# A change to a kernel

A Trainium2 kernel in Tile. Each change is traced through the code before it is run; then its result is given, and at the end why.

## The inputs

From the reference program:

~~~python
D_MODEL = 1024
BATCH = 1
SEQ = 512
DEPTH = 2
HEAD_DIM = 64
EPS = 1e-6
N_BRANCH = 3
CONV_WIDTH = D_MODEL
CONV_KERNEL = 31
RET_HEADS = 4
RET_QK_DIM = D_MODEL // RET_HEADS
RET_V_DIM = 2 * RET_QK_DIM
RET_CHUNK = 128
RET_THETA = 10000.0
ATTN_HEADS = D_MODEL // HEAD_DIM
ATTN_KV_HEADS = 4
ATTN_WINDOW = 128
ATTN_BLOCK = 128
ROPE_THETA = 500000.0
ROPE_DIM = HEAD_DIM // 4
IN_SPLITS = (
    2 * CONV_WIDTH,
    CONV_WIDTH,
    RET_HEADS * RET_QK_DIM,
    RET_HEADS * RET_QK_DIM,
    RET_HEADS * RET_V_DIM,
    RET_HEADS * RET_V_DIM,
    ATTN_HEADS * HEAD_DIM,
    ATTN_KV_HEADS * HEAD_DIM,
    ATTN_KV_HEADS * HEAD_DIM,
    ATTN_HEADS * HEAD_DIM,
    N_BRANCH * D_MODEL,
)
IN_WIDTH = sum(IN_SPLITS)
DEPTH_2 = 1
CHUNK = 64
GM_BLOCK = 128
GM_GROUP_DIM = 128
GM_WIDTH = D_MODEL
GM_GROUPS = GM_WIDTH // GM_GROUP_DIM
HG_DK = 128
HG_DV = 128
HG_HEADS = D_MODEL // 128
HG_KWIDTH = HG_HEADS * HG_DK
HG_WIDTH = HG_HEADS * HG_DV
HG_CHUNK = 16
def setup_inputs(seed=0):
    out = dict(first_inputs(seed))
    for name, value in second_inputs(seed + 1).items():
        if name != "x":
            out[name + "_2"] = value
    return out
def setup_inputs(seed=0):
    import zlib
    import numpy as np
    out = dict(_drawn_inputs(seed))
    spreads = {}
    factors = {'conv_b': 3.066,
     'conv_ln_g': 5.144,
     'conv_ln_b': 5.909,
     'q_norm_g': 8.0,
     'k_norm_g': 8.0,
     'attn_sink': 8.0}
    for name, (base, spread) in spreads.items():
        noise = np.random.default_rng([zlib.crc32(name.encode()), seed]).standard_normal(out[name].shape)
        drawn = base * np.exp(spread * noise) if base else spread * noise
        out[name] = __import__('jax').numpy.asarray(drawn.astype(out[name].dtype))
    for name, factor in factors.items():
        out[name] = (out[name] * factor).astype(out[name].dtype)
    return out
~~~

## The kernel

This version passes the check below. Parts that the changes do not touch are left out, as marked.

~~~python
import math
from contextlib import ExitStack
import numpy as np
import concourse.bass as bass
import concourse.tile as tile
from concourse import mybir
from concourse._compat import with_exitstack
F32 = mybir.dt.float32
F32R = mybir.dt.float32r
I32 = mybir.dt.int32
AF = mybir.ActivationFunctionType
ALU = mybir.AluOpType
AX = mybir.AxisListType
PSUM = bass.MemoryType.PSUM
D = 1024
S = 512
KT = D // 128
NT = S // 128
DFF = 2816
FT = DFF // 128
NSLOT = 69
WB = 3
NBLOCKS = 3808 + 8 * FT + 32
NCHUNK = NBLOCKS // 8
O_GLU, O_CG, O_RQ, O_RK, O_RV, O_RG = 0, 2048, 3072, 4096, 5120, 7168
O_AQ, O_AK, O_AV, O_AG, O_GL = 9216, 10240, 10496, 10752, 11776
U2, V2, Q2, F2, I2, G2, GA2, GB2 = (1024 * i for i in range(8))
CK = {}
_c = 0
for _n, _w in (("ident", 128), ("cos", 512), ("sin", 512), ("diff", 896), ("amask", 384),
               ("acos", 64), ("asin", 64), ("m1", 128), ("m2", 128)):
    CK[_n] = (_c, _w)
    _c += _w
CK_W = _c
VK = {}
# ... lines 36 to 45 left out
VK_W = _c
ALPHA = 2.0 ** 0.25
ALL, HALVES = slice(0, 512), (slice(0, 256), slice(256, 512))
FULL_1, FULL_2 = 2, 3
MC = 6
C_OUT, C_V, C_O = 2 * 156 - 8, 2 * 156, 2 * 156 + 4 + 64 + 16
HOLD = set(range(C_OUT + FULL_1, C_OUT + 8)) | set(range(C_O + FULL_2, C_O + 8))
class Kern:
    def __init__(self, ctx, tc, ap):
        self.tc, self.nc, self.ap = tc, tc.nc, ap
        nc = self.nc
        self.V, self.A, self.T = nc.vector, nc.scalar, nc.tensor
        pool = lambda n, b, **k: ctx.enter_context(tc.tile_pool(name=n, bufs=b, **k))
        self.cp = pool("cp", 1)
        self.sp = pool("sp", NSLOT)
        self.rp = pool("rp", WB)
# ... lines 62 to 77 left out
    def nm(self, p):
        self.n += 1
        return f"{p}{self.n}"
    def slot(self, dt=F32):
        return self.sp.tile([128, 512], dt, tag="s", name=self.nm("s"))
    def small(self, shape, dt=F32, tag="m", bufs=3):
        return self.smp.tile(shape, dt, tag=f"{tag}{shape[1]}", name=self.nm("m"), bufs=bufs)
    def mm(self):
        return self.mmp.tile([128, 512], F32, tag="mm", name=self.nm("pm"))
    def acc(self):
        return self.acp.tile([128, 512], F32, tag="ac", name=self.nm("pa"))
    def misc(self):
        return self.mip.tile([128, 512], F32, tag="mi", name=self.nm("pi"))
    def ck(self, n):
        o, w = CK[n]
        return self.ckt[:, o:o + w]
    def vk(self, n, l=None):
        o, w = VK[(n, l) if l is not None else n]
        return self.vkt[:, o:o + w]
    def _load_raw(self):
        if self.nraw < NCHUNK:
            g = self.nraw
            t = self.rp.tile([128, 1024], F32, tag="raw", name=f"raw{g}")
            self.nc.sync.dma_start(t, self.ap["w"][g])
            self.raw[g] = t
            self.nraw += 1
    def _split_next(self):
# ... lines 105 to 107 left out
        while self.nraw <= c:
            self._load_raw()
        raw = self.raw.pop(c)
        if c in HOLD:
            parts = [self.split(raw[:, i * 512:i * 512 + 512]) for i in range(2)]
            self.hi[c], self.lo[c] = [x[0] for x in parts], [x[1] for x in parts]
        else:
            h = self.hp.tile([128, 1024], F32R, tag="hi", name=f"hi{c}")
            l = self.lp.tile([128, 1024], F32R, tag="lo", name=f"lo{c}")
            self.A.copy(h, raw)
            self.V.tensor_tensor(out=l, in0=raw, in1=h.bitcast(F32), op=ALU.subtract)
            self.hi[c], self.lo[c] = h, l
        self.nsplit += 1
# ... lines 121 to 134 left out
    def mm3(self, out, lh, ll, rh, rl, start, stop):
        T = self.T
        T.matmul(out, lhsT=lh, rhs=rh, start=start, stop=False)
        T.matmul(out, lhsT=lh, rhs=rl, start=False, stop=False)
        T.matmul(out, lhsT=ll, rhs=rh, start=False, stop=stop)
    def fm(self, key, cols, rhs, blocks=None, ts=None):
        ps = self.mm()
        if ts is not None:
            ps = ps[:, 0:ts.stop - ts.start]
        for k, (rh, rl) in enumerate(rhs):
            wh, wl = self.take(key, 128 * k, cols) if blocks is None else blocks[k]
            if ts is not None:
                rh, rl = rh[:, ts], rl[:, ts]
            self.mm3(ps, wh, wl, rh, rl, k == 0, k == len(rhs) - 1)
        return ps
    def tm(self, key, cols, h, halves=False):
        ps = [self.acc() for _ in range(NT)]
        for tiles in ((0, 1), (2, 3)) if halves else (range(NT),):
            for k in range(KT):
                wh, wl = self.take(key, 128 * k, cols, 512)
                hh, hl = h[k]
                for t in tiles:
                    ts = slice(t * 128, t * 128 + 128)
                    self.mm3(ps[t], hh[:, ts], hl[:, ts], wh, wl, k == 0, k == KT - 1)
                if k % 2 == 1 and (k < KT - 1 or 0 in tiles and halves):
                    yield None
        yield ps
    def split(self, src):
        h, l = self.slot(F32R), self.slot(F32R)
        self.A.copy(h, src)
        self.V.tensor_tensor(out=l, in0=src, in1=h.bitcast(F32), op=ALU.subtract)
        return h, l
    def tt(self, out, a, b, op):
        return self.V.tensor_tensor(out=out, in0=a, in1=b, op=op)
    def stt(self, out, a, s, b, op0, op1):
        self.V.scalar_tensor_tensor(out=out, in0=a, scalar=s, in1=b, op0=op0, op1=op1)
    def ts(self, out, a, s1, s2, op0, op1=None):
        if op1 is None:
            self.V.tensor_scalar(out=out, in0=a, scalar1=s1, scalar2=None, op0=op0)
        else:
            self.V.tensor_scalar(out=out, in0=a, scalar1=s1, scalar2=s2, op0=op0, op1=op1)
    def act(self, out, a, f, scale=1.0, bias=0.0, accum=None):
        kw = {} if accum is None else {"accum_out": accum}
        self.A.activation(out, a, f, bias=bias, scale=scale, **kw)
    def rsqrt(self, v, n):
        i = self.small([128, n], I32, tag="i")
        y = self.small([128, n])
        a = self.small([128, n])
        self.ts(i, v.bitcast(I32), 1, None, ALU.logical_shift_right)
        self.ts(y.bitcast(I32), i, -1.0, float(0x5F3759DF), ALU.mult, ALU.add)
        for _ in range(3):
            self.tt(a, y, y, ALU.mult)
            self.stt(a, a, -0.5, v, ALU.mult, ALU.mult)
            self.stt(y, a, 1.5, y, ALU.add, ALU.mult)
        return y
    def token_sums(self, t, ts=slice(0, S)):
        ps = self.misc()
        n = (ts.stop - ts.start) // 128
        for i in range(n):
            o = ts.start + i * 128
            self.T.matmul(ps[:, i:i + 1], lhsT=t[:, o:o + 128], rhs=self.ones[:, 0:1],
                          start=True, stop=True, skip_group_check=True)
        return ps[:, 0:n]
    def spread(self, r):
        n = r.shape[1]
        dg = self.slot()[:, 0:128 * n]
        self.tt(dg.rearrange("p (t m) -> p t m", t=n), self.ck("ident").unsqueeze(1).to_broadcast([128, n, 128]),
                r.unsqueeze(2).to_broadcast([128, n, 128]), ALU.mult)
        ps = self.misc()[:, 0:128 * n]
        self.T.matmul(ps, lhsT=self.ones, rhs=dg, start=True, stop=True)
        return ps
    def var_eps(self, src, n, scale, eps):
        v = self.small([128, n])
        self.ts(v, src, scale, eps, ALU.mult, ALU.add)
        return v
    def sq_add(self, acc, x, ts=slice(0, S)):
        sq = self.slot()
        self.act(sq[:, ts], x[:, ts], AF.Square)
        if acc is None:
            return sq
        self.tt(acc[:, ts], acc[:, ts], sq[:, ts], ALU.add)
        return acc
    def sum_add(self, acc, xs, m, ts=slice(0, S)):
        if m == 1:
            acc = self.slot()
            self.tt(acc[:, ts], xs[0][:, ts], xs[1][:, ts], ALU.add)
        elif m > 1:
            self.tt(acc[:, ts], acc[:, ts], xs[m][:, ts], ALU.add)
        return acc
    def scaled(self, x, g):
        h, l = self.slot(F32R), self.slot(F32R)
        self.act(h, x, AF.Copy, scale=g)
        self.stt(l, x, g, h.bitcast(F32), ALU.mult, ALU.subtract)
        return h, l
    def rms_r(self, acc):
        r = self.rsqrt(self.var_eps(self.token_sums(acc), NT, 1.0 / D, 1e-6), NT)
        self.r = r
        r2 = self.small([128, NT], tag="r2")
        self.tt(r2, r, r, ALU.mult)
        self.r2 = r2
        self.rb = self.spread(r)
    def rms_h(self, xs, g, ks):
        rb, h, late = self.rb, self.h, []
        for k in ks:
            t = self.slot()
            self.stt(t, xs[k], g[:, k:k + 1], rb, ALU.mult, ALU.mult)
            hh, hl = self.slot(F32R), self.slot(F32R)
            self.A.copy(hh, t)
            late.append((hl, t, hh))
            h.append((hh, hl))
            if len(late) > 1:
                self.low(*late[-2])
        self.low(*late[-1])
    def low(self, l, x, h):
        self.tt(l, x, h.bitcast(F32), ALU.subtract)
    def step_ln(self, st, xs, m, ts, eps):
        n = (ts.stop - ts.start) // 128
        if m < MC:
            st["acc"] = self.sum_add(st.get("acc"), xs, m, ts)
            if m < MC - 1:
                return None
            c = self.small([128, n])
            self.ts(c, self.token_sums(st.pop("acc"), ts), 1.0 / (128 * MC), None, ALU.mult)
            cb = self.spread(c)
            q = None
            for k in range(KT):
                self.tt(xs[k][:, ts], xs[k][:, ts], cb, ALU.subtract)
                if k < MC:
                    q = self.sq_add(q, xs[k], ts)
            st["q"] = [q]
            return None
        st["q"].append(self.sq_add(None, xs[m], ts))
        if m < KT - 1:
            return None
        ps = self.misc()
        for i in range(n):
            tok = slice(ts.start + i * 128, ts.start + i * 128 + 128)
            for o, parts in ((0, xs[MC:]), (n, st["q"])):
                for x in parts:
                    self.T.matmul(ps[:, o + i:o + i + 1], lhsT=x[:, tok], rhs=self.ones[:, 0:1], start=x is parts[0],
                                  stop=x is parts[-1], skip_group_check=True)
        d, v, d2 = self.small([128, n]), self.small([128, n]), self.small([128, n])
        self.ts(d, ps[:, 0:n], 1.0 / D, None, ALU.mult)
        self.ts(v, ps[:, n:2 * n], 1.0 / D, eps, ALU.mult, ALU.add)
        self.tt(d2, d, d, ALU.mult)
        self.tt(v, v, d2, ALU.subtract)
        r = self.rsqrt(v, n)
        db = self.spread(d)
        for k in range(KT):
            self.tt(xs[k][:, ts], xs[k][:, ts], db, ALU.subtract)
        return self.spread(r)
    def ln_h(self, xs, rb, g, b, ts, h):
        late = []
        for k in range(KT):
            t = xs[k][:, ts]
            self.stt(t, t, g[:, k:k + 1], rb, ALU.mult, ALU.mult)
            if len(h) == k:
                h.append((self.slot(F32R), self.slot(F32R)))
            hh, hl = h[k][0][:, ts], h[k][1][:, ts]
            self.act(hh, t, AF.Identity, bias=b[:, k:k + 1])
            late.append((hl, t, b[:, k:k + 1], hh.bitcast(F32), ALU.add, ALU.subtract))
            if k > 0:
                self.stt(*late[k - 1])
        self.stt(*late[-1])
    def unit(self):
        for _ in range(self.bg_rate):
            if self.bg is None:
                return
            try:
                next(self.bg)
            except StopIteration:
                self.bg = None
    def drain(self):
        while self.bg is not None:
            try:
                next(self.bg)
            except StopIteration:
                self.bg = None
    def go(self, *gens):
        for g in gens:
            for _ in g:
                self.unit()
    def weave(self, dense, core, nd=1):
        dl, cl = True, True
        while dl or cl:
            for _ in range(nd):
                if dl:
                    try:
                        next(dense)
                        self.unit()
                    except StopIteration:
                        dl = False
            if cl:
                try:
                    next(core)
                except StopIteration:
                    cl = False
    def conv_ab(self, l, ms):
        for m in ms:
            pb = self.fm(("w_in", l), O_GLU + D + m * 128, self.h)
            t = self.slot()
            self.act(t, pb, AF.Tanh, scale=0.5)
            yield
            pa = self.fm(("w_in", l), O_GLU + m * 128, self.h)
            v = self.slot()
            self.stt(v, t, 1.0, pa, ALU.add, ALU.mult)
            self.cv.append(v)
            yield
    def conv_taps(self, l):
        dw = self.small([128, 248], tag="dw", bufs=1)
        self.ts(dw, self.vk("dw", l), 0.5, None, ALU.mult)
        cb = self.vk("conv_b", l)
        ys, acc = [], None
        for m in range(KT):
            v = self.cv[m]
            self.cv[m] = None
            y = self.slot()
            self.ts(y, v, dw[:, m * 31 + 15:m * 31 + 16], cb[:, m:m + 1], ALU.mult, ALU.add)
            yield
            for k in range(31):
# ... lines 355 to 366 left out
        for _ in range(3):
            yield
        ps = self.token_sums(acc)
        m_ = self.small([128, NT])
        self.ts(m_, ps, 1.0 / D, None, ALU.mult)
        for _ in range(3):
            yield
        mb = self.spread(m_)
        sq = None
        for k in range(KT):
            self.tt(ys[k], ys[k], mb, ALU.subtract)
            sq = self.sq_add(sq, ys[k])
            yield
        for _ in range(3):
            yield
        r = self.rsqrt(self.var_eps(self.token_sums(sq), NT, 1.0 / D, 1e-6), NT)
        for _ in range(3):
            yield
        rb = self.spread(r)
        g, b = self.vk("ln_g", l), self.vk("ln_b", l)
        for k in range(KT):
            y = ys[k]
            self.tt(y, y, rb, ALU.mult)
            self.ts(y, y, g[:, k:k + 1], b[:, k:k + 1], ALU.mult, ALU.add)
            t = self.slot()
# ... lines 392 to 395 left out
    def conv_gate(self, l):
        self.yc = []
        for k in range(KT):
            ps = self.fm(("w_in", l), O_CG + k * 128, self.h)
            t, y = self.slot(), self.slot()
            self.act(t, ps, AF.Tanh, scale=0.5)
            self.stt(t, t, 1.0, ps, ALU.add, ALU.mult)
            self.stt(y, self.cy[k], 0.25, t, ALU.mult, ALU.mult)
            self.cy[k] = None
            self.yc.append(self.split(y))
            yield
    def branch_out(self, l, i, key, ys):
        bg = self.hbg
        for m in range(KT):
# ... lines 410 to 415 left out
            for k in range(n):
                wh, wl = self.take(key, 128 * k, m * 128)
                rh, rl = ys[k]
                self.mm3(ps, wh, wl, rh, rl, k == 0, k == n - 1)
                if k % 8 == 7 and k < n - 1:
                    yield
            if self.first_branch:
# ... lines 423 to 428 left out
            yield
        self.first_branch = False
    def ret_table(self, l, hd):
        df = self.ck("diff")
        e = self.ep.tile([128, 896], F32, tag="e", name=self.nm("e"))
        u = self.ep.tile([128, 896], F32, tag="e", name=self.nm("e"))
        self.ts(e, df, 0.0, self.lg[:, hd:hd + 1], ALU.max, ALU.mult)
        self.ts(u, df, 0.0, self.nlg[:, 4 + hd:5 + hd], ALU.min, ALU.mult)
        self.tt(e, e, u, ALU.add)
        self.act(e, e, AF.Exp)
        return e
    def ret_rot(self, l, off):
        cos, sin = self.ck("cos"), self.ck("sin")
        p1 = self.fm(("w_in", l), off, self.h)
        a, b = self.slot(), self.slot()
# ... lines 444 to 449 left out
        self.tt(d, p2, cos, ALU.mult)
        self.tt(a, a, c, ALU.subtract)
        last = self.tt(b, b, d, ALU.add)
        self.rotated = [self.split(a), self.split(b)]
        self.last = last
        yield
    def ret_qk(self, l, hd):
        yield from self.ret_rot(l, O_RQ + hd * 256)
        q = self.rotated
        yield from self.ret_rot(l, O_RK + hd * 256)
        self.rqk[hd] = (q, self.rotated)
        with self.tc.issue_after(self.last.ins):
            self.retE[hd] = self.ret_table(l, hd)
    def ret_v(self, l, hd):
        for ps in self.tm(("w_in", l), O_RV + hd * 512, self.h):
            if ps is not None:
                self.rv[hd] = [self.split(p) for p in ps]
            yield
    def ret_gate(self, l, hd):
        for m in range(4):
            ps = self.fm(("w_in", l), O_RG + hd * 512 + m * 128, self.h)
            t = self.slot()
            self.act(t, ps, AF.Tanh, scale=0.5)
            self.stt(t, t, 1.0, ps, ALU.add, ALU.mult)
            self.rg.append(t)
            yield
    def ret_core(self, hd):
        q, k = self.rqk.pop(hd)
        v = self.rv.pop(hd)
        e = self.retE.pop(hd)
        o = [self.acc() for _ in range(NT)]
        prev = None
        for j in range(NT + 1):
            cur = None
            if j < NT:
                ps = self.misc()
                js = slice(j * 128, j * 128 + 128)
                for x in range(2):
                    self.mm3(ps, k[x][0][:, js], k[x][1][:, js], q[x][0], q[x][1], x == 0, x == 1)
                a = self.slot()
                self.stt(a, ps, 1.0 / 16.0, e[:, 384 - 128 * j:896 - 128 * j], ALU.mult, ALU.mult)
                cur = self.split(a)
            if prev is not None:
                for i in range(NT):
                    si = slice(i * 128, i * 128 + 128)
                    self.mm3(o[i], prev[0][:, si], prev[1][:, si], v[j - 1][0], v[j - 1][1], j == 1, j == NT)
            prev = cur
            yield
        st = self.small([128, 4 * 6], tag="st")
        mv = self.small([128, 8], tag="mv")
        on = []
# ... lines 501 to 504 left out
        for i in range(NT):
            self.V.bn_stats(out=st[:, 6 * i:6 * i + 6], in_=on[i])
            self.V.bn_aggr(out=mv[:, 2 * i:2 * i + 2], in_=st[:, 6 * i:6 * i + 6])
        mvr = mv.rearrange("p (t s) -> p t s", s=2)
        var = self.small([128, NT])
        self.ts(var.unsqueeze(2), mvr[:, :, 1:2], 1e-6, None, ALU.add)
        r = self.rsqrt(var, NT)
        nb = self.small([128, NT])
        self.stt(nb.unsqueeze(2), mvr[:, :, 0:1], -1.0, r.unsqueeze(2), ALU.mult, ALU.mult)
        for t in range(NT):
            self.act(on[t], on[t], AF.Identity, scale=r[:, t:t + 1], bias=nb[:, t:t + 1])
        yield
        for m in range(4):
            ps = self.misc()
            for i in range(NT):
                self.T.transpose(ps[:, i * 128:i * 128 + 128], on[i][:, m * 128:m * 128 + 128], self.ck("ident"))
            y = self.rg.pop(0)
            self.stt(y, y, 0.5, ps, ALU.mult, ALU.mult)
            self.yr.append(y)
            yield
    def att_norm(self, ps, w, g, out, raw):
        nh = w // 64
        ss = self.small([128, NT * nh], tag="ss")
        for t in range(NT):
# ... lines 529 to 533 left out
            self.tt(x[:, 0:w].rearrange("p (h d) -> p h d", d=64), ps[t][:, 0:w].rearrange("p (h d) -> p h d", d=64),
                    g.unsqueeze(1).to_broadcast([128, nh, 64]), ALU.mult)
            out.append(x)
        yield
        by_t = lambda x: x.rearrange("p (t h) -> p t h", t=NT)
        if raw:
            self.tt(by_t(ss), by_t(ss), self.r2.unsqueeze(2).to_broadcast([128, NT, nh]), ALU.mult)
        r = self.rsqrt(self.var_eps(ss, NT * nh, 1.0 / 64, 1e-6), NT * nh)
        if raw:
            self.tt(by_t(r), by_t(r), self.r.unsqueeze(2).to_broadcast([128, NT, nh]), ALU.mult)
        yield
        cos, sin = self.ck("acos"), self.ck("asin")
        for t in range(NT):
            x = out[t][:, 0:w].rearrange("p (h d) -> p h d", d=64)
            self.tt(x, x, r[:, t * nh:t * nh + nh].unsqueeze(2).to_broadcast([128, nh, 64]), ALU.mult)
            a, b = self.small([128, 128], tag="ra", bufs=1), self.small([128, 128], tag="rb", bufs=1)
            av = a[:, 0:nh * 16].rearrange("p (h d) -> p h d", d=16)
            bv = b[:, 0:nh * 16].rearrange("p (h d) -> p h d", d=16)
            ct = cos[:, t * 16:t * 16 + 16].unsqueeze(1).to_broadcast([128, nh, 16])
            s0 = sin[:, t * 16:t * 16 + 8].unsqueeze(1).to_broadcast([128, nh, 8])
            s1 = sin[:, t * 16 + 8:t * 16 + 16].unsqueeze(1).to_broadcast([128, nh, 8])
            self.tt(av, x[:, :, 0:16], ct, ALU.mult)
            self.tt(bv[:, :, 0:8], x[:, :, 8:16], s0, ALU.mult)
# ... lines 557 to 559 left out
    def att_T(self, xs, p):
        ps = self.misc()
        for t in range(NT):
            self.T.transpose(ps[:, t * 128:t * 128 + 128], xs[t][:, p * 128:p * 128 + 128], self.ck("ident"))
        return self.split(ps)
    def att_kv(self, l, xg, xs):
        for ps in self.tm(("w_in", l), O_AK, xg):
            if ps is None:
                yield
        self.rms_h(xs, self.vk("norm_g", l), range(KT // 2))
        self.av = []
        for i in range(2):
            h, lo = self.slot(F32R), self.slot(F32R)
            for j in range(2):
                t = 2 * i + j
                c = slice(j * 256, j * 256 + 256)
                r = self.r[:, t:t + 1]
                self.act(h[:, c], ps[t][:, 256:512], AF.Copy, scale=r)
                self.stt(lo[:, c], ps[t][:, 256:512], r, h[:, c].bitcast(F32), ALU.mult, ALU.subtract)
            self.av.append((h, lo))
        ks = []
        nrm = self.att_norm(ps, 256, self.vk("kg", l), ks, True)
        next(nrm)
        yield
        self.pending = self.att_kT(nrm, ks)
    def att_kT(self, nrm, ks):
        yield from nrm
        self.kT = []
        for p in range(2):
            self.kT.append(self.att_T(ks, p))
            yield
    def att_q(self, l, g):
        key = ("aq", l)
        for ps in self.tm(key, g * 512, self.h):
            if ps is None:
                yield
        qs = []
        nrm = self.att_norm(ps, 512, self.vk("qg", l), qs, False)
        next(nrm)
        yield
        self.pending = self.att_qT(nrm, qs)
    def att_qT(self, nrm, qs):
        yield from nrm
        qT = []
        for p in range(4):
            qT.append(self.att_T(qs, p))
            yield
        self.qT = qT
    def att_gate(self, l, g):
        sg = []
        for p in range(4):
            ps = self.fm(("ag", l), g * 512 + p * 128, self.h)
            t = self.slot()
            self.act(t, ps, AF.Tanh, scale=0.5)
            self.stt(t, t, 1.0, ps, ALU.add, ALU.mult)
            sg.append(t)
            yield
        self.asg = sg
    def att_core(self, l, g):
# ... lines 619 to 623 left out
        for it in range(len(iters) + 2):
            if 0 <= it - 2:
                n, hb = iters[it - 2]
                pt = s2.pop(it - 2)
                hs = slice(hb * 64, hb * 64 + 64)
                ps = self.misc()
                for x, (jb, ph, pl) in enumerate(pt):
                    c = (jb % 2) * 256 + g * 128
                    vh, vl = av[jb // 2]
                    self.mm3(ps, vh[:, c:c + 128], vl[:, c:c + 128], ph, pl, x == 0, x == len(pt) - 1)
                ns = slice(n * 128, n * 128 + 128)
                for p in range(4):
                    self.stt(ya[p][hs, ns], sg[p][hs, ns], 0.5, ps[hs, p * 128:p * 128 + 128], ALU.mult, ALU.mult)
            if 0 <= it - 1 < len(iters):
                n, hb = iters[it - 1]
                pr = s1.pop(it - 1)
                j0 = max(0, n - 1)
                pt = []
                for x in range(min(NT, n + 2) - j0):
                    ps = self.misc()
                    for p in range(4):
                        self.T.transpose(ps[:, p * 128:p * 128 + 128], pr[p][:, x * 128:x * 128 + 128],
                                         self.ck("ident"))
                    h, lo = self.split(ps)
                    pt.append((j0 + x, h, lo))
                s2[it - 1] = pt
            if it < len(iters):
                n, hb = iters[it]
                hs = slice(hb * 64, hb * 64 + 64)
                j0, j1 = max(0, n - 1) * 128, min(NT, n + 2) * 128
                w = j1 - j0
                m0 = 128 if n == 0 else 0
                mask = self.ck("amask")[:, m0:m0 + w]
                rm = self.small([128, 4], tag="rm")
                rs = self.small([128, 4], tag="rs")
                hh = 8 * g + 4 * hb
                sps = []
                for p in range(4):
                    ps = self.acc()
                    qh, ql = qT[p]
                    ns = slice(n * 128, n * 128 + 128)
                    self.mm3(ps[:, 0:w], qh[hs, ns], ql[hs, ns], kT[0][hs, j0:j1], kT[1][hs, j0:j1], True, True)
                    self.V.tensor_tensor_reduce(out=ps[:, 0:w], in0=ps[:, 0:w], in1=mask, scale=1.0, scalar=-3.0e38,
                                                op0=ALU.add, op1=ALU.max, accum_out=rm[:, p:p + 1])
# ... lines 668 to 689 left out
    def run_pending(self):
        g, self.pending = self.pending, None
        yield from g
    def layer(self, l, xs, acc, xg):
        A = self.vk
# ... lines 695 to 698 left out
        xs = acc = xg = None
# ... lines 700 to 712 left out
        self.rqk, self.rv, self.retE = {}, {}, {}
        self.merged, self.first_branch = [], True
        kpost = self.run_pending()
        self.weave(self.att_q(l, 0), kpost)
# ... lines 717 to 732 left out
            def dense(hd=hd):
                yield from self.ret_gate(l, hd)
                if hd < 3:
                    yield from self.ret_qk(l, hd + 1)
# ... lines 737 to 752 left out
        xs = []
# ... lines 754 to 758 left out
        if l == 0:
            acc, xg = None, []
            for m in range(KT):
# ... lines 762 to 764 left out
                xg.append(self.scaled(x, self.vk("norm_g", 1)[:, m:m + 1]))
                acc = self.sq_add(acc, x)
                self.nc.sync.dma_start(self.xd[m], x)
            return xs, acc, xg
# ... lines 769 to 771 left out
    def by_halves(self, key, full, mg, xs, g, b, h):
        todo = [(m, ALL) for m in range(full)] + [(m, ts) for ts in HALVES for m in range(full, KT)]
        blocks, st = {}, {}
        for m, ts in todo:
            if m not in blocks:
                blocks[m] = [self.take(key, 128 * k, m * 128) for k in range(KT)]
            ps = self.fm(None, None, mg, blocks[m], ts)
            x = xs[m][:, ts]
            self.stt(x, ps, 0.5, x, ALU.mult, ALU.add)
            for hs in HALVES if ts is ALL else (ts,):
                rb = self.step_ln(st.setdefault(hs.start, {}), xs, m, hs, 1e-5)
                if rb is not None:
                    self.ln_h(xs, rb, g, b, hs, h)
    def load2(self, name):
        t = [self.slot(), self.slot()]
        for i in range(2):
            self.nc.sync.dma_start(t[i], self.ap["c2_" + name][i])
        return t
    def gelu2(self, z):
        w = self.slot()
        self.act(w, z, AF.Square)
        self.ts(w, w, 0.044715, 1.0, ALU.mult, ALU.add)
        self.tt(w, w, z, ALU.mult)
        self.act(w, w, AF.Tanh, scale=math.sqrt(2.0 / math.pi))
        self.stt(w, w, 1.0, z, ALU.add, ALU.mult)
        return w
    def tmproj(self, off, bias, post, groups, halves=False):
        for g in groups:
            for ps in self.tm("w_in_2", off + g * 512, self.h, halves and g == 0):
                if ps is not None:
                    for t in range(NT):
                        z = self.slot()
                        self.tt(z, ps[t], bias[g], ALU.add)
                        post(g, t, z)
                yield
    def gm_norm(self, gv):
        gg, gb = self.load2("gm_g"), self.load2("gm_b")
        self.vn = {}
        for t in range(NT):
            st = self.small([128, 12], tag="st")
            mv = self.small([128, 2], tag="mv")
            for g in range(2):
                self.V.bn_stats(out=st[:, 6 * g:6 * g + 6], in_=gv[g, t])
            self.V.bn_aggr(out=mv, in_=st)
            var = self.small([128, 1])
            self.ts(var, mv[:, 1:2], 4e-5, None, ALU.add)
            r = self.rsqrt(var, 1)
            for g in range(2):
                x = gv.pop((g, t))
                self.ts(x, x, mv[:, 0:1], r, ALU.subtract, ALU.mult)
                self.tt(x, x, gg[g], ALU.mult)
                self.tt(x, x, gb[g], ALU.add)
                self.vn[g, t] = x
                yield
    def gm_u(self):
# ... lines 827 to 829 left out
        for c in range(KT):
# ... lines 831 to 833 left out
            u = self.gelu2(z)
            mx = self.misc()
            cs = slice((c % 4) * 128, (c % 4) * 128 + 128)
            for n in range(NT):
                self.T.matmul(mx[:, n * 128:n * 128 + 128], lhsT=self.vn[c // 4, n][:, cs], rhs=wS[c // 4][:, cs],
                              start=True, stop=True, skip_group_check=True)
            t = self.slot()
            self.tt(t.rearrange("p (n t) -> p n t", n=NT), mx.rearrange("p (n t) -> p n t", n=NT),
                    bs[c // 4][:, cs].unsqueeze(1).to_broadcast([128, NT, 128]), ALU.add)
            self.stt(t, u, 0.5, t, ALU.mult, ALU.mult)
            self.ya2.append(self.split(t))
            yield
    def hg_lb(self):
        lb = self.vk("lb")
        m, e = self.small([128, 8], tag="q"), self.small([128, 16], tag="q")
        self.tt(m, lb[:, 0:8], lb[:, 8:16], ALU.max)
        self.tt(e[:, 0:8], lb[:, 0:8], m, ALU.subtract)
        self.tt(e[:, 8:16], lb[:, 8:16], m, ALU.subtract)
        self.act(e, e, AF.Exp)
        self.tt(m, e[:, 0:8], e[:, 8:16], ALU.add)
        self.V.reciprocal(out=m, in_=m)
# ... lines 855 to 877 left out
    def hg_q(self, hd):
        b, hb = self.vk("b_in"), self.hb
        ps = self.fm("w_in_2", Q2 + hd * 128, self.h)
        z, t = self.slot(), self.slot()
        self.act(z, ps, AF.Identity, bias=b[:, 16 + hd:17 + hd])
        self.act(t, ps, AF.Tanh, scale=0.5, bias=hb[:, 16 + hd:17 + hd])
        self.stt(z, t, 1.0, z, ALU.add, ALU.mult)
        self.hq[hd] = z
        yield
    def hg_core(self, hd):
        V = self.V
        k, f, q = self.hk[hd], self.hf[hd], self.hq.pop(hd)
        self.hk[hd] = self.hf[hd] = None
        b = self.slot()
        V.tensor_tensor_scan(out=b, data0=self.scanm, data1=f, initial=0.0, op0=ALU.mult, op1=ALU.add)
        ch = lambda x: x.rearrange("p (c k) -> p c k", k=16)
        P, E, M = (self.slot() for _ in range(3))
        self.tt(ch(E), ch(b)[:, :, 15:16].to_broadcast([128, 32, 16]), ch(b), ALU.subtract)
        self.act(P, b, AF.Exp)
        self.act(M, b, AF.Exp, scale=-1.0)
# ... lines 898 to 904 left out
        d1 = self.small([128, 16], tag="d1")
        self.tt(d1.unsqueeze(2), d0[:, :, 0, :], d0[:, :, 1, :], ALU.mult)
        d1r = d1.rearrange("p (c h) -> p c h", h=2)
        d2 = self.small([128, 8], tag="d2")
        self.tt(d2.unsqueeze(2), d1r[:, :, 0:1], d1r[:, :, 1:2], ALU.mult)
        d2r = d2.rearrange("p (c h) -> p c h", h=2)
        d3 = self.small([128, 4], tag="d3")
        self.tt(d3.unsqueeze(2), d2r[:, :, 0:1], d2r[:, :, 1:2], ALU.mult)
        yield
        m1, m2 = (self.ck(x).unsqueeze(1).to_broadcast([128, NT, 128]) for x in ("m1", "m2"))
        bl = lambda x: x.rearrange("p (n t) -> p n t", n=NT)
        def scores(x):
            ps = self.acc()
            for t in range(NT):
                ts = slice(t * 128, t * 128 + 128)
                self.T.matmul(ps[:, ts], lhsT=x[:, ts], rhs=qd[:, ts], start=True, stop=True, skip_group_check=True)
            return ps
        sc, s2 = self.slot(), self.slot()
# ... lines 923 to 925 left out
        x = pr(ke, 16)[:, :, 0, :]
        self.tt(x, x, d0[:, :, 1, :].to_broadcast([128, 16, 16]), ALU.mult)
        x = pr(qd, 16)[:, :, 1, :]
        self.tt(x, x, d0[:, :, 0, :].to_broadcast([128, 16, 16]), ALU.mult)
        yield
        ps = scores(ke)
        for a in (0, 64):
            V.tensor_copy(bl(sc)[a:a + 32, :, a + 32:a + 64], bl(ps)[a:a + 32, :, a + 32:a + 64])
        x = pr(ke, 32)[:, :, 0, :]
        self.tt(x, x, d1r[:, :, 1:2].to_broadcast([128, 8, 32]), ALU.mult)
        x = pr(qd, 32)[:, :, 1, :]
        self.tt(x, x, d1r[:, :, 0:1].to_broadcast([128, 8, 32]), ALU.mult)
        yield
        ps = self.misc()
        for t in range(NT):
            o = t * 128
            self.T.matmul(ps[0:64, t * 64:t * 64 + 64], lhsT=ke[:, o:o + 64], rhs=qd[:, o + 64:o + 128],
                          start=True, stop=True, skip_group_check=True)
        V.tensor_copy(bl(sc)[0:64, :, 64:128], ps[0:64, 0:256].rearrange("p (n t) -> p n t", n=NT))
        x = pr(ke, 64)[:, :, 0, :]
        self.tt(x, x, d2r[:, :, 1:2].to_broadcast([128, 4, 64]), ALU.mult)
        x = pr(qd, 64)[:, :, 1, :]
        self.tt(x, x, d2r[:, :, 0:1].to_broadcast([128, 4, 64]), ALU.mult)
        yield
        ps = self.misc()
        for t in range(NT):
            ts = slice(t * 128, t * 128 + 128)
            self.T.transpose(ps[:, ts], ke[:, ts], self.ck("ident"))
        kEt = self.slot()
        self.A.copy(kEt, ps)
        es = slice((hd % 4) * 128, (hd % 4) * 128 + 128)
        iv = [self.hv[hd // 4, t][:, es] for t in range(NT)]
        us = self.misc()
        for t in range(NT - 1):
            ts = slice(t * 128, t * 128 + 128)
            self.T.matmul(us[:, ts], lhsT=kEt[:, ts], rhs=iv[t], start=True, stop=True, skip_group_check=True)
        st = self.slot()
        V.tensor_copy(st[:, 128:256], us[:, 0:128])
        for j in range(1, NT - 1):
            ts = slice(j * 128 + 128, j * 128 + 256)
            self.stt(st[:, ts], st[:, j * 128:j * 128 + 128], d3[:, j:j + 1], us[:, j * 128:j * 128 + 128],
                     ALU.mult, ALU.add)
        yield
        o = self.misc()
        for t in range(NT):
            ts = slice(t * 128, t * 128 + 128)
            self.T.matmul(o[:, ts], lhsT=iv[t], rhs=sc[:, ts], start=t == 0, stop=False, skip_group_check=True)
        for j in range(1, NT):
            js = slice(128 * j, 128 * j + 128)
            self.T.matmul(o[:, js], lhsT=st[:, js], rhs=qd[:, js], start=False, stop=j == NT - 1, skip_group_check=True)
        sq, os_ = self.slot(), self.slot()
        self.act(sq, o, AF.Square)
# ... lines 978 to 981 left out
        yield
        self.ts(hss[:, hd % 2 * 4:hd % 2 * 4 + 4], self.token_sums(sq), 1.0 / 128, 1e-6, ALU.mult, ALU.add)
        self.ho[hd] = (os_, hss)
    def hg_g(self, h0):
        b, hb, og = self.vk("b_in"), self.hb, self.vk("hg_g")
        r = self.rsqrt(self.ho[h0][1], 8)
        for hd in (h0, h0 + 1):
            ps = self.fm("w_in_2", G2 + hd * 128, self.h)
# ... lines 990 to 993 left out
            c = hd % 2 * 4
            rb = self.spread(r[:, c:c + 4])
            o = self.ho.pop(hd)[0]
            self.stt(o, o, og[:, hd:hd + 1], rb, ALU.mult, ALU.mult)
            self.stt(o, o, 0.5, z, ALU.mult, ALU.mult)
            self.yb2[hd] = self.split(o)
# ... lines 1000 to 1015 left out
    def block2(self, h):
        V = self.V
# ... lines 1018 to 1024 left out
        def post_v(g, t, z):
            gv[g, t] = self.gelu2(z)
        self.go(self.tmproj(V2, bv, post_v, range(2), True))
        bv = None
        self.hv = {}
        bi = self.load2("b_i")
        def post_i(g, t, z):
            self.hv[g, t] = z
# ... lines 1033 to 1047 left out
        self.yb2 = [None] * KT
        wa = self.out2(GA2, "w_a_2", self.ya2, True)
        for c in range(KT):
            self.act(self.hf[c], self.hf[c], AF.Ln)
        self.go(self.hg_q(0), self.hg_q(1))
        def dense(p):
            for hd in range(2 * p + 2, min(2 * p + 4, KT)):
                yield from self.hg_q(hd)
            for _ in range(4):
                next(wa)
                yield
            if p > 0:
                yield from self.hg_g(2 * p - 2)
# ... lines 1061 to 1066 left out
        ys, self.yb2 = self.yb2, None
        self.go(self.out2(GB2, "w_b_2", ys, False))
        ys = None
        mg = Late([lambda y=y: self.split(y) for y in self.merged])
        self.merged = None
        xs = []
# ... lines 1073 to 1105 left out
            self.stt(b, t, 0.5, b, ALU.mult, ALU.add)
            base.append(b)
        pw = None
        hid = []
        for f in range(FT):
            pg = self.fm("w_ffn_gate_2", f * 128, h1)
            t, s = self.slot(), self.slot()
            self.act(t, pg, AF.Tanh, scale=0.5)
            self.stt(s, t, 1.0, pg, ALU.add, ALU.mult)
            pu = self.fm("w_ffn_up_2", f * 128, h1)
            self.stt(s, s, 0.5, pu, ALU.mult, ALU.mult)
            hid.append(self.split(s))
        h1 = None
        g, b = self.vk("ln2_g"), self.vk("ln2_b")
        for ts in HALVES:
            st = {}
            for m in range(KT):
                ps = self.fm("w_ffn_down_2", m * 128, hid, None, ts)
                x = base[m][:, ts]
                self.tt(x, x, ps, ALU.add)
                rb = self.step_ln(st, base, m, ts, 1e-5)
            for k in range(KT):
                x = base[k][:, ts]
                self.stt(x, x, g[:, k:k + 1], rb, ALU.mult, ALU.mult)
                self.act(x, x, AF.Identity, bias=b[:, k:k + 1])
                self.nc.sync.dma_start(self.ap["out"][k][:, ts], x)
    def weave_gen(self, a, b):
        gens = [a, b]
        while gens:
            for g in list(gens):
                try:
                    next(g)
                except StopIteration:
                    gens.remove(g)
                yield
    def weave2(self, dense, core):
        dl = cl = True
        while dl or cl:
            for _ in range(2):
                if dl:
                    try:
                        next(dense)
                        self.unit()
                    except StopIteration:
                        dl = False
            for _ in range(3):
                if cl:
                    try:
                        next(core)
                    except StopIteration:
                        cl = False
    def run(self):
        nc = self.nc
        self.ones = self.cp.tile([128, 128], F32, name="ones")
        self.V.memset(self.ones, 1.0)
        first = self.small([128, 1], tag="first", bufs=1)
        self.act(first, self.ones[:, 0:1], AF.Exp)
        self.vkt = self.cp.tile([128, VK_W], F32, name="vkt")
        o, w = VK["norm_g", 0]
        nc.sync.dma_start(self.vkt[:, o:o + w], self.ap["vk"][:, o:o + w])
        xs = [self.slot() for _ in range(KT)]
        for k in range(KT):
            nc.sync.dma_start(xs[k], self.ap["xT"][k])
            if k in (0, 2, 5):
                self._load_raw()
        self.ckt = self.cp.tile([128, CK_W], F32, name="ckt")
        o, w = CK["ident"]
        nc.sync.dma_start(self.ckt[:, o:o + w], self.ap["ck"][:, o:o + w])
        o, w = VK["norm_g", 0]
        nc.sync.dma_start(self.vkt[:, o + w:], self.ap["vk"][:, o + w:])
        o, w = CK["ident"]
        nc.sync.dma_start(self.ckt[:, o + w:], self.ap["ck"][:, o + w:])
        self.xd = self.dp.tile([KT, 128, 512], F32, name="xd")
        self.xsrc = self.ap["xT"]
        acc, xg = None, []
        for k in range(KT):
            xg.append(self.scaled(xs[k], self.vk("norm_g", 0)[:, k:k + 1]))
            acc = self.sq_add(acc, xs[k])
        xs, acc, xg = self.layer(0, xs, acc, xg)
        self.block2(self.layer(1, xs, acc, xg))
        assert self.pos == NBLOCKS, self.pos
class Late:
    def __init__(self, fs):
        self.fs, self.got = fs, []
    def __len__(self):
        return len(self.fs)
    def __getitem__(self, i):
        while len(self.got) < min(i + 3, len(self.fs)):
            n = len(self.got)
            self.got.append(self.fs[n]())
            self.fs[n] = None
        return self.got[i]
    def __iter__(self):
        for i in range(len(self)):
            yield self[i]
@with_exitstack
def emit(ctx: ExitStack, tc: tile.TileContext, ap, plan):
    k = Kern(ctx, tc, ap)
    k.run()
    plan.extend(k.plan)
def shape_constants():
    f = np.float32
    a = np.zeros((128, CK_W), f)
    def put(n, v):
        o, w = CK[n]
        a[:, o:o + w] = v
    put("ident", np.eye(128, dtype=f))
    half = 128
    inv = f(10000.0) ** (-np.arange(half, dtype=f) / f(half))
    ang = (np.arange(S, dtype=f)[None, :] * inv[:, None]).astype(np.float64)
    put("cos", np.cos(ang))
# ... lines 1217 to 1230 left out
def kernel(**inputs):
    import concourse.bacc as _bacc
    from concourse.bass_utils import run_bass_kernel_spmd as _run
    x = {k: np.asarray(v) for k, v in inputs.items()}
    nc = _bacc.Bacc("TRN2", target_bir_lowering=False, num_devices=1)
    arrays, ap = {}, {}
    def inp(name, arr=None, shape=None):
        if arr is not None:
            arrays[name] = np.ascontiguousarray(arr)
            shape = arr.shape
        ap[name] = nc.dram_tensor(name, tuple(shape), F32, kind="ExternalInput").ap()
    inp("xT", x["x"][0].T.reshape(KT, 128, S))
    inp("pT", x["p_2"][0, 0].T.reshape(2, 128, S))
    inp("ck", shape_constants())
    vk = np.zeros((128, VK_W), np.float32)
    def put(key, v):
        o, w = VK[key]
        vk[:, o:o + w] = v
# ... lines 1249 to 1266 left out
    def wide(v):
        return np.broadcast_to(v.reshape(2, 1, 512), (2, 128, 512))
# ... lines 1269 to 1276 left out
    ap["out"] = nc.dram_tensor("out", (KT, 128, S), F32, kind="ExternalOutput").ap()
    plan = []
    with tile.TileContext(nc) as tc:
        emit(tc, ap, plan)
    mats = {}
# ... lines 1282 to 1302 left out
~~~

## The check

Each version is built for the chip and then run in the instruction-level simulator with its race detector on. The run must end, and the outputs must be finite and agree with the reference within bounds. A version can fail by a data race, a semaphore race, a deadlock, NaN or inf, wrong values, a read of memory that it has not written, or a refusal by the build. The simulator fills memory that was never written with NaN and refuses most reads of bytes that still belong to an earlier tile. Tile gives a tile its slot at its first write; tiles of one tag take their slots in the order in which the code first writes them, while other ready work may be reordered; a deadlock over slots is found when the kernel is built. The race detector takes semaphore waits and drains, with what follows from them, as order. Queue order serves between TensorE's matmuls and transposes, except in the row-tile case below; on another engine it does not order a compute instruction's write after an earlier compute instruction's read, whatever the distance. It also counts as data races, when nothing orders them, two engines on one PSUM bank and 32-partition quadrant, reads included; two matmuls from different row tiles of one tiling mode into one bank and quadrant; and two Pool instructions in which different Q7 cores both read or both write the same 16 partitions, the cores being counted from each operand's start partition. A wait on an engine's compute instruction covers its earlier compute instructions. Most reads of SBUF or PSUM bytes last written under another tensor's name are refused, padding included.

## Change 1, to the kernel above

~~~diff
--- before.py
+++ after.py
@@ -198,7 +198,7 @@
     def spread(self, r):
         n = r.shape[1]
         dg = self.slot()[:, 0:128 * n]
-        self.tt(dg.rearrange("p (t m) -> p t m", t=n), self.ck("ident").unsqueeze(1).to_broadcast([128, n, 128]),
+        self.dg = self.tt(dg.rearrange("p (t m) -> p t m", t=n), self.ck("ident").unsqueeze(1).to_broadcast([128, n, 128]),
                 r.unsqueeze(2).to_broadcast([128, n, 128]), ALU.mult)
         ps = self.misc()[:, 0:128 * n]
         self.T.matmul(ps, lhsT=self.ones, rhs=dg, start=True, stop=True)
@@ -253,36 +253,39 @@
             st["acc"] = self.sum_add(st.get("acc"), xs, m, ts)
             if m < MC - 1:
                 return None
-            c = self.small([128, n])
-            self.ts(c, self.token_sums(st.pop("acc"), ts), 1.0 / (128 * MC), None, ALU.mult)
-            cb = self.spread(c)
+            cb = self.acc()[:, 0:128 * n]
+            self.T.matmul(cb, lhsT=self.mean, rhs=st.pop("acc")[:, ts], start=True, stop=True)
             q = None
             for k in range(KT):
                 self.tt(xs[k][:, ts], xs[k][:, ts], cb, ALU.subtract)
                 if k < MC:
                     q = self.sq_add(q, xs[k], ts)
-            st["q"] = [q]
+            st["q"], st["ps"] = q, self.acc()
             return None
-        st["q"].append(self.sq_add(None, xs[m], ts))
-        if m < KT - 1:
+        ps = st["ps"]
+        last = m == KT - 1
+        self.col_sums(ps, 0, n, xs[m], ts, m == MC, last)
+        if not last:
+            st["q"] = self.sq_add(st["q"], xs[m], ts)
             return None
-        ps = self.misc()
-        for i in range(n):
-            tok = slice(ts.start + i * 128, ts.start + i * 128 + 128)
-            for o, parts in ((0, xs[MC:]), (n, st["q"])):
-                for x in parts:
-                    self.T.matmul(ps[:, o + i:o + i + 1], lhsT=x[:, tok], rhs=self.ones[:, 0:1], start=x is parts[0],
-                                  stop=x is parts[-1], skip_group_check=True)
+        self.col_sums(ps, n, n, st["q"], ts, False, False)
+        self.col_sums(ps, n, n, self.sq_add(None, xs[m], ts), ts, False, True)
         d, v, d2 = self.small([128, n]), self.small([128, n]), self.small([128, n])
         self.ts(d, ps[:, 0:n], 1.0 / D, None, ALU.mult)
+        db = self.spread(d)
+        self.tt(d2, d, d, ALU.mult)
         self.ts(v, ps[:, n:2 * n], 1.0 / D, eps, ALU.mult, ALU.add)
-        self.tt(d2, d, d, ALU.mult)
         self.tt(v, v, d2, ALU.subtract)
-        r = self.rsqrt(v, n)
-        db = self.spread(d)
-        for k in range(KT):
-            self.tt(xs[k][:, ts], xs[k][:, ts], db, ALU.subtract)
-        return self.spread(r)
+        rb = self.spread(self.rsqrt(v, n))
+        with self.tc.issue_after(self.dg.ins):
+            for k in range(KT):
+                self.tt(xs[k][:, ts], xs[k][:, ts], db, ALU.subtract)
+        return rb
+    def col_sums(self, ps, o, n, x, ts, start, stop):
+        for i in range(n):
+            c = ts.start + i * 128
+            self.T.matmul(ps[:, o + i:o + i + 1], lhsT=x[:, c:c + 128], rhs=self.ones[:, 0:1], start=start and i == 0, stop=stop,
+                          skip_group_check=True)
     def ln_h(self, xs, rb, g, b, ts, h):
         late = []
         for k in range(KT):
@@ -1158,6 +1161,8 @@
         nc = self.nc
         self.ones = self.cp.tile([128, 128], F32, name="ones")
         self.V.memset(self.ones, 1.0)
+        self.mean = self.cp.tile([128, 128], F32, name="mean")
+        self.V.memset(self.mean, 1.0 / (128 * MC))
         first = self.small([128, 1], tag="first", bufs=1)
         self.act(first, self.ones[:, 0:1], AF.Exp)
         self.vkt = self.cp.tile([128, VK_W], F32, name="vkt")
~~~

### Trace

1. Hunks in order.
- `spread`: stores the DVE multiply in `self.dg`; operands are unchanged.
- `step_ln`, centring: the small tile `c`, `token_sums` and `spread(c)` go. A matmul of `self.mean` with the sum writes `cb`, 256 columns of an `acc` PSUM tile.
- `step_ln`, statistics: `st["q"]` becomes one tile, and `st["ps"]` is an `acc` tile used at m = 6 and 7.
- End: the `spread(d)`, `d2` and `v` order changes. The eight subtractions of `db` come after `spread(rsqrt)`, under `issue_after`.
- `col_sums`: new, one-column matmuls into `ps[:, o+i]`.
- `run`: `self.mean`, [128, 128] fp32, memset to 1/768.

2. Is `self.mean` written before use, and legal? `self.V.memset(self.mean, 1.0 / (128 * MC))` is at the start of `run`, on the same tile and over all of it. Its first reader is in block 2. It costs 512 bytes per partition. `__init__` is partly left out, so the SBUF total cannot be formed; the growth is small.

3. Does the new matmul give the old `cb`? It computes out[p, t] = sum over q of mean[q, p] * acc[q, t], which is the sum over 128 partitions divided by 768, repeated on every partition. For the first half `ts` is 0:256, so rhs is [128, 256] and the output is 256 fp32, 1 KiB, within one 2 KiB bank. Both operands are fp32 in SBUF. The sum tile was written by `sum_add` at m = 1 and added to at m = 2..5, exactly over `ts`. Rounding of 1/768 moves the centre by a relative 1e-7, and the leftover mean in chunks 0..5 is negligible after division by 1024. The value matches.

4. The centring loop. `xs[k][:, ts] - cb` runs for k = 0..7. For k = 6 and 7 it acts on residuals that have not yet had their matmul added, as before; the later `self.stt(x, ps, 0.5, x, ...)` adds to the centred value. Squares for k = 0..5 go into `q`: k = 0 returns the new tile, and k = 1..5 add. DVE reads at most one PSUM operand here, `cb`.

5. Written bits in `col_sums`, with n = 2.
- m = 6, i = 0: start True clears the bank's bits over all four quadrants and writes column 0.
- m = 6, i = 1: start False. Column 1's bit is clear, so it overwrites.
- m = 7, d columns: start False. Columns 0 and 1 add `xs[7]`, with stop True.
- m = 7, q: columns 2 and 3 have clear bits, so the first pass of `st["q"]` overwrites and the second pass adds the squares of chunk 7.

Does the stop at the d columns disturb columns 2 and 3? The Trainium skill's PSUM page says the last flag has no observable effect and that only a first-flag matmul clears bits. No second start reaches this bank during the group, which corrects any worry about four open groups: only one first flag is used.

6. Could column 1 be issued ahead of the start matmul? Both read `xs[6]` halves made by one `stt`, so they become ready together, and they write one tile in the same bank on TensorE. Tile keeps queue order for that pair, and `hg_core` builds `o` on the same form with `start=t == 0`. All matmuls of `col_sums` contract over 128 partitions, so row tiles do not arise between them. Column 0 at m = 7 adds after its start through a same-byte dependency.

7. Are all squares counted? At m = 6, `st["q"] = self.sq_add(st["q"], xs[m], ts)` adds chunk 6 to chunks 0..5, after `xs[6]` received its output. At m = 7 `st["q"]` is summed and then `sq_add(None, xs[7], ts)`. All eight chunks enter once. The d columns hold only 6 and 7, because chunks 0..5 sum to zero after centring, as the earlier version also assumed. Then v = q/1024 + eps - d*d, the same formula.

8. Do the two halves mix banks? `by_halves` with full 2 or 3 interleaves the halves only for m < 3; then half 0 runs m = full..7, and half 1 follows. `st["ps"]` belongs to each half's dict. If a tile stays held while its dict lives, the peak is `ps` of half 0, `ps` of half 1 and `cb` of half 1, three `acc` tiles. `tm` and `ret_core` hold four at once, so the pool has at least four buffers. In `block2`'s last loop `st = {}` is fresh for each half. The printed users between m = 5 and m = 7 are `fm`, on `mm` tiles. That pool count suffices.

9. `misc` demand. The old tail wrote the statistics tile, `db` and `rb` in `misc`; now only `db` and `rb` are written. However, `rb` is first written before the subtractions that read `db`, so both may be live. Does this block with few buffers? The buffer count is left out. The subtractions wait only for `db` and the second `dg`, which come before the `rb` matmul and do not depend on it. Even if that matmul had to wait for `db`'s bank, the DVE subtractions could go on and free it. No cycle.

10. Which instruction does `issue_after(self.dg.ins)` name? `self.dg` was overwritten by the second `spread`, so it is the multiply with r. `self.tt` returns the instruction, and `self.last.ins` is used likewise. The edge goes from a DVE instruction to later DVE ones. The r multiply depends on `v`, `d2`, `ps` and xs reads, all ahead of the subtractions. Its slot comes after the first `dg`'s, and no slot release in this tail hangs on a subtraction, since the `xs` tiles live on. No cycle. The edge carries no data, and none is needed: the read of `db` and the write-after-read against `col_sums` and `sq_add` are tracked accesses.

11. Small tiles, tag `m2`, three buffers. First writes are now d, d2, v, y, a. d is last read by `spread(d)` and `d*d`, both before `rsqrt`; d2 is last read by `v - d2`. So y and a find buffers once those finish. Previously d was read after `rsqrt` in code order, so this order is easier. If the Python names d and d2 kept buffers until return, the old d, v, d2, y, a would have met the same limit, and the buffer need has not grown. `i` has its own tag.

12. Slots. `spread(c)` gave up one, and the held squares fall from three tiles to one plus a temporary. Demand does not rise. DVE reads of `ps` follow the final TensorE write to that bank by a tracked dependency, and `ln_h` reads the `rb` returned as before.

13. Weighing. No fault was found. The riskiest new access is column 1, and then columns 2 and 3, written without a start in a bank used earlier by other groups; `start=start and i == 0` at m == MC closes it, with queue order on TensorE. What remains is the unseen SBUF total against 512 more bytes and the unseen pool counts. The forecast is a pass.

Verdict before the run: it passes the check (chance of passing: 86 in 100).

### Result

The version passed the check.

## Why change 1 passed

A near version produced NaN or inf:

~~~text
NonfiniteError: dt.float32@s2461_18567_set:[[512, 128], [1, 512]]_acted has 16 nonfinite elements, 0.0244140625%
~~~

From that version to this one:

~~~diff
--- before.py
+++ after.py
@@ -269,5 +269,5 @@
             st["q"] = self.sq_add(st["q"], xs[m], ts)
             return None
-        self.col_sums(ps, n, n, st["q"], ts, True, False)
+        self.col_sums(ps, n, n, st["q"], ts, False, False)
         self.col_sums(ps, n, n, self.sq_add(None, xs[m], ts), ts, False, True)
         d, v, d2 = self.small([128, n]), self.small([128, n]), self.small([128, n])
@@ -285,5 +285,5 @@
         for i in range(n):
             c = ts.start + i * 128
-            self.T.matmul(ps[:, o + i:o + i + 1], lhsT=x[:, c:c + 128], rhs=self.ones[:, 0:1], start=start, stop=stop,
+            self.T.matmul(ps[:, o + i:o + i + 1], lhsT=x[:, c:c + 128], rhs=self.ones[:, 0:1], start=start and i == 0, stop=stop,
                           skip_group_check=True)
     def ln_h(self, xs, rb, g, b, ts, h):
~~~

The weak place is four column sums sharing one PSUM bank. At m = 6, `start=start and i == 0` lets column 0 clear the bank's bits once. Column 1 then overwrites because its bit is clear. At m = 7 both d columns add. With `False, False`, columns 2 and 3 overwrite on `st["q"]` and add chunk 7's squares.

The near version starts every column. At m = 6 column 1's start clears column 0's bit, so column 0 loses chunk 6 at m = 7. Column 3's start clears column 2's bit, so the next squares overwrite chunks 0..6. The first 128 tokens of each half get a variance from chunk 7 alone. It stays positive, since d² is at most one eighth of that chunk's squares over 1024, so `rsqrt` is not the direct source. Likely the oversized normalised values overflow a later activation, such as `self.act(M, b, AF.Exp, scale=-1.0)`; the message names only an acted tile with 16 nonfinite elements.

The rule is the PSUM skill page's: a first-flag matmul clears bits over the whole 2 KiB bank in the quadrants written. The earlier kernel finished each column's group before the next start, so its clears were harmless.

On a chip. No chip run of this version is shown, and a pass in the simulator leaves that open.

The trace in hindsight. Step 5 decided it, tracing every column's bit through m = 6 and m = 7. One phrase there is false: "only a first-flag matmul clears bits". The PSUM page says a PE transpose of 1- or 2-byte elements clears the bank's bits too; none enters this fp32 group, so the finding stands. Step 2's "first reader is in block 2" rests on left-out callers, and `C_OUT = 2 * 156 - 8` with `self.block2(self.layer(1, xs, acc, xg))` points to the end of layer 1 instead; the memset precedes both. Step 10's "no slot release in this tail hangs on a subtraction" is false: the `misc` tile of `db` is released only after the subtractions that read it, as step 9 itself says. There is still no cycle, because the `dg` multiply they follow does not wait for that release. Steps 8 and 9 reason without the printed pool counts, and step 2 without an SBUF total. The pass settles for this build that the space suffices and that `issue_after` and the two `misc` tiles make no cycle.

To carry over. When several matmul accumulation groups stay open in one PSUM bank and quadrant, follow each column's written bit through every start flag: only the first matmul issued there may start, and groups already finished are the only ones a later start leaves unharmed.
